# A change to a kernel

A Trainium2 kernel in raw Bass. Each change is traced through the code before it is run; then its result is given, and at the end why.

## The inputs

From the reference program:

~~~python
D_MODEL = 1024
BATCH = 1
SEQ = 256
DEPTH = 2
N_A_LAYERS = DEPTH // 2
N_B_LAYERS = DEPTH - N_A_LAYERS
N_DENSE = (DEPTH + 1) // 2
N_MOE = DEPTH // 2
CONV_K = 31
N_HEADS = 16
HEAD_DIM = D_MODEL // N_HEADS
MOBA_BLOCK = 256
MOBA_TOPK = 3
Q_CHUNK = 32
D_FF = ((8 * D_MODEL // 3 + 255) // 256) * 256
N_EXPERTS = 8
TOP_K_EXPERTS = 2
D_FF_EXPERT = 7 * D_MODEL // 2
ALPHA = (2.0 * DEPTH) ** 0.25
BETA = (8.0 * DEPTH) ** -0.25
LN_EPS = 1e-5
NEG_INF = -1e30
ADA_INIT = 0.5
DEPTH_2 = 1
CHUNK = 64
N_PREV_CHUNKS = 8
BAND = (N_PREV_CHUNKS + 1) * CHUNK
HEAD_DIM_2 = 64
N_HEADS_ATTN = 8
N_HEADS_RWKV = 8
D_ATTN = N_HEADS_ATTN * HEAD_DIM_2
D_RWKV = N_HEADS_RWKV * HEAD_DIM_2
REL_CLIP = 128
DECAY_LORA = 64
AAA_LORA = 64
MV_LORA = 32
GATE_LORA = 160
N_GROUPS = 4
EXPERTS_PER_GROUP = 8
N_EXPERTS_2 = N_GROUPS * EXPERTS_PER_GROUP
TOP_K_IN_GROUP = 2
D_EXPERT = 256
D_PLE = 256
DEEPNORM_ALPHA = (2 * DEPTH_2) ** 0.25
DEEPNORM_BETA = (8 * DEPTH_2) ** -0.25
Q0 = 0
def setup_inputs(seed=0):
    out = dict(first_inputs(seed))
    for name, value in second_inputs(seed + 1).items():
        if name != "x":
            out[name + "_2"] = value
    return out
def setup_inputs(seed=0):
    import zlib
    import numpy as np
    out = dict(_drawn_inputs(seed))
    spreads = {}
    factors = {'ada_b': 3.056,
     'conv_in_b': 4.486,
     'conv_dw_b': 4.397,
     'conv_norm_b': 5.362,
     'conv_out_b': 3.159,
     'kv_ada_b': 4.901,
     'router_b': 2.863,
     'rel_bias_2': 36.92,
     'decay_up_2': 7.658,
     'aaa_base_2': 6.919,
     'k_k_2': 54.183,
     'k_a_2': 8.0,
     'r_k_2': 3.43,
     'gn_g_2': 29.677,
     'gn_b_2': 38.956,
     'router_grp_bias_2': 8.0,
     'router_exp_bias_2': 21.713,
     'w_branch_attn_2': 2.682}
    for name, (base, spread) in spreads.items():
        noise = np.random.default_rng([zlib.crc32(name.encode()), seed]).standard_normal(out[name].shape)
        drawn = base * np.exp(spread * noise) if base else spread * noise
        out[name] = jnp.asarray(drawn.astype(out[name].dtype))
    for name, factor in factors.items():
        out[name] = (out[name] * factor).astype(out[name].dtype)
    return out
~~~

## The kernel

This version passes the check below. Parts that the changes do not touch are left out, as marked.

~~~python
import math
from contextlib import ExitStack
import concourse.bass as bass
from concourse import mybir
F32 = mybir.dt.float32
F32R = mybir.dt.float32r
I32 = mybir.dt.int32
ALU = mybir.AluOpType
ACT = mybir.ActivationFunctionType
AX = mybir.AxisListType.X
P = 128
UNIT = 2048
# ... lines 13 to 18 left out
class Tally:
# ... lines 20 to 22 left out
        self.banks, self.rot, self.occupant = {}, {}, {}
    def sem(self, name):
        if name not in self.sems:
            self.sems[name] = self.ctx.enter_context(self.nc.semaphore(name.replace(" ", "_")))
        return self.sems[name]
    def mark(self, label, sem, value):
        self.marks[label] = (sem, value)
    def at(self, label):
        if label not in self.marks and not self.known:
            return self.sem("stored"), 1
        sem, value = self.marks.get(label) or self.known[label]
        return self.sem(sem), value
class Engine:
    def __init__(self, tally, eng, name):
        self.t, self.eng, self.name = tally, eng, name
        self.stage = "start"
        self.last = None
    def tick(self, label=None):
        name = f"{self.name} {self.stage}"
        self.t.count[name] = self.t.count.get(name, 0) + 1
        self.last = (name, self.t.count[name])
        if label:
            self.t.mark(label, *self.last)
        return self.t.sem(name)
    def own(self):
        return self.t.sem(self.last[0]), self.last[1]
class Moe:
    def __init__(self, name, experts, together, first, groups, f):
        self.name, self.E, self.G, self.first, self.groups, self.f = name, experts, together, first, groups, f
# ... lines 52 to 61 left out
    at, n = {}, 0
# ... lines 63 to 68 left out
        at[name] = n
        n += rows
    return at, n
def block_pair(nc, A, out, known):
    D, S = 1024, A["x"].shape[1]
    KT, TT = D // P, S // P
# ... lines 75 to 87 left out
    def add(key, w, c0, cols=256, kt=KT, split=True, r0=0):
        src = w[r0:r0 + kt * P, c0:c0 + cols].rearrange("(k p) n -> p k n", p=P)
        units.append((key, split, kt, cols, src))
# ... lines 91 to 102 left out
        add(("conv g", j), w, D + 256 * j)
    ada(0, 2, 6)
    for j in range(4):
        add(("ada", 2, j), A["kv_ada_w"], 256 * j, split=False)
    for j in range(4):
        add(("conv_out", j), A["conv_out_w"][0], 256 * j)
    for j in range(4, 8):
        add(("ada", 2, j), A["kv_ada_w"], 256 * j, split=False)
    w13, w2 = A["ffn_w13"][0], A["ffn_w2"][0]
# ... lines 112 to 118 stand in the diff
    for j in range(NP):
        add(("ffn a", j), w13, 256 * j)
        add(("ffn b", j), w13, FF + 256 * j)
        if j:
            down(j - 1)
    down(NP - 1)
    ada(1, 1, 2)
    for j in range(4):
        add(("k", j), A["w_kv"], 256 * j)
# ... lines 128 to 184 left out
    at_unit = {u[0]: n for n, u in enumerate(units)}
# ... lines 186 to 192 left out
    with ExitStack() as ctx:
        T = Tally(nc, ctx, known)
        def sb(name, shape, dt=F32):
            return ctx.enter_context(nc.sbuf_tensor(name, shape, dt))
        raw_at = -(-nc.sbuf_base // 32) * 32
        ring_raw = sb("ring_raw", [P, RAW, UNIT])
        ring_hi = sb("ring_hi", [P, SPLIT, UNIT], F32R)
        ring_lo = sb("ring_lo", [P, SPLIT, UNIT], F32R)
# ... lines 201 to 207 stand in the diff
        GlF = nc.alloc_sbuf_tensor_at("GlF", [P, KT, S], F32, offset=g_at + 4 * KT * S)
        HhF = nc.alloc_sbuf_tensor_at("HhF", [P, KT, S], F32, offset=arena)
        HlF = nc.alloc_sbuf_tensor_at("HlF", [P, KT, S], F32, offset=arena + 4 * KT * S)
        tA, tB, tD, scr, tC = (sb(n, [P, KT, S]) for n in ("tA", "tB", "tD", "scr", "tC"))
        xg_hi = nc.alloc_sbuf_tensor_at("xg_hi", [P, 8, KT, P], F32R, offset=arena)
        xg_lo = nc.alloc_sbuf_tensor_at("xg_lo", [P, 8, KT, P], F32R, offset=arena + 4 * 8 * KT * P)
        cols = sb("cols", [P, KT, NROW])
        mods = sb("mods", [P, NV, KT])
# ... lines 216 to 235 left out
        before = sb("before", [P, P])
# ... lines 237 to 261 left out
        most = sb("most", [P, 2])
# ... lines 263 to 268 left out
        def weights(n):
            key, split, kt, c, _ = units[n]
            if split:
                s = split_before[n] % SPLIT
                return view(ring_hi, s, kt, c), view(ring_lo, s, kt, c)
            return view(ring_raw, n % RAW, kt, c), None
# ... lines 275 to 278 left out
        def take(pe, job, group="A"):
            i = T.rot.get(group, 0)
            T.rot[group] = i + 1
            b = GROUPS[group][i % len(GROUPS[group])]
            if T.occupant.get(b):
                pe.eng.wait_ge(*T.at("ev " + T.occupant[b]))
            T.occupant[b] = job
            T.banks[job] = b
            return bank[b]
        def ps(job):
            return bank[T.known.get("bank", {}).get(job, 0)]
# ... lines 290 to 348 left out
        def split_hi(act, upto):
            while nxt["act"] <= min(upto, len(units) - 1):
# ... lines 351 to 354 left out
                key, split, kt, c, _ = units[n]
# ... lines 356 to 363 left out
        def split_lo(dve, upto):
            while nxt["dve"] <= min(upto, len(units) - 1):
# ... lines 366 to 369 left out
                key, split, kt, c, _ = units[n]
# ... lines 371 to 382 left out
        def attention(pe, name, heads, Q, K, V, between=None):
# ... lines 384 to 405 left out
            def values(j):
# ... lines 407 to 410 left out
                for n in range(2):
                    h = 2 * j + n
                    mm(b[half(h)[1], 0:S], V[:, 0, 64 * h:64 * h + 64], prT[:, h % 3, 0:2 * P], start=True, stop=False,
                       skip_group_check=True)
                for n in range(2):
                    h = 2 * j + n
                    mm(b[half(h)[1], P:S], V[:, 1, 64 * h:64 * h + 64], prT[:, h % 3, 2 * P:3 * P], start=False,
                       stop=True, skip_group_check=True).then_inc(pe.tick(f"mm {name} o {h}"), 1)
# ... lines 419 to 428 left out
        def lora_pe(pe):
            mm = nc.tensor.matmul
            blk = lambda w, j, i: w[:, (2 * j + i) * P:(2 * j + i + 1) * P]
# ... lines 432 to 442 left out
        def gate_lora_pe(pe):
            mm = nc.tensor.matmul
            blk = lambda w, j, i: w[:, (2 * j + i) * P:(2 * j + i + 1) * P]
# ... lines 446 to 457 left out
        def head_sums_pe(pe, name, tile, ready):
            pe.eng.wait_ge(*T.at("head mask"))
            pe.eng.wait_ge(*T.at(ready))
# ... lines 461 to 465 left out
        def rwkv_pe(pe):
# ... lines 467 to 485 left out
            def tok(a):
                cs = slice(a * P, (a + 1) * P)
# ... lines 488 to 490 left out
            def outer(a, name, l, rr):
                cs = slice(a * P, (a + 1) * P)
# ... lines 493 to 552 left out
            def state_p(c):
# ... lines 554 to 556 left out
                for h in range(HEADS2):
                    r, i, _ = of_head(h)
# ... lines 559 to 561 left out
            def state_u(c):
                b0, _ = by_chunk(c)
# ... lines 564 to 573 left out
            def state_s(c):
                b0, _ = by_chunk(c)
# ... lines 576 to 587 left out
            def y_v(a):
# ... lines 589 to 591 left out
                for h in range(HEADS2):
                    mm(out_block(a, h), Vtok[:, a, 64 * h:64 * h + 64], ArkT[a][:, h, :], start=h < 2, stop=False,
                       skip_group_check=True)
            def y_s(c):
                _, t64 = by_chunk(c)
                a = c // 2
                pe.eng.wait_ge(*T.at(f"S {c}"))
                for h in range(HEADS2):
                    r, i, _ = of_head(h)
                    o = ps_y[a][r, i * P + 64 * (c % 2):i * P + 64 * (c % 2) + 64]
                    mm(o, Sc[r, i, :], rt_[r, i, t64], start=False, stop=False,
                       skip_group_check=True).then_inc(pe.tick(f"mm ys {c}"), 1)
            def y_u(a):
# ... lines 605 to 607 left out
                for h in range(HEADS2):
                    last = mm(out_block(a, h), U[:, 64 * h:64 * h + 64], ArbT[a][:, h, :], start=False, stop=True,
                              skip_group_check=True)
# ... lines 611 to 671 left out
        def shift_act(act):
            run = nc.scalar.activation
            act.eng.wait_ge(*T.at("mix 7"))
            run(tB[0:64, 7, :], tB[0:64, 4, :], ACT.Tanh).then_inc(act.tick("tanh w"), 1)
            run(tB[:, 5:7, :], tB[:, 5:7, :], ACT.Sigmoid).then_inc(act.tick("sigmoid g"), 1)
# ... lines 677 to 713 left out
        def rwkv_act(act):
# ... lines 715 to 761 left out
            run(gate_b[:, 0:4, :], gate_raw, ACT.Copy).then_inc(act.tick("gate raw"), 1)
# ... lines 763 to 785 left out
            act.eng.wait_ge(*T.at("gate raw"))
            for j in range(2):
                s = slice(4 * j, 4 * j + 4)
                run(gate_b[:, s, :], gate_b[:, s, :], ACT.Sigmoid).then_inc(act.tick("gate b"), 1)
# ... lines 790 to 795 left out
            for j in range(2):
                act.eng.wait_ge(*T.at(f"y out {j}"))
                s = slice(2 * j, 2 * j + 2)
                run(Hl[:, s, :], yw[:, s, :], ACT.Copy).then_inc(act.tick(f"hi wb {2 * j}"), 1)
# ... lines 800 to 808 left out
        def decay_dve(dve):
# ... lines 810 to 816 left out
            for k in range(4):
                for c in range(4):
                    cs = slice(64 * c, 64 * c + 64)
                    nc.vector.tensor_tensor_scan(uF[:, 256 * k + 64 * c:256 * k + 64 * c + 64],
                                                          ones[:, 0:64], wide[:, k, cs], 0.0, ALU.mult, ALU.add).then_inc(dve.tick(), 1)
# ... lines 822 to 868 left out
        def rwkv_dve(dve):
# ... lines 870 to 957 left out
            def y_lo(j):
                s, l = slice(2 * j, 2 * j + 2), slice(4 + 2 * j, 6 + 2 * j)
                dve.eng.wait_ge(*T.at(f"hi wb {2 * j}"))
                tt(Hl[:, l, :], yw[:, s, :], Hl[:, s, :].bitcast(F32), ALU.subtract).then_inc(dve.tick(f"lo wb {j}"), 1)
# ... lines 962 to 987 left out
        def tok_parts(m, j):
            s = (split_before[m.first] + 2) % SPLIT
            both = [ring[:, s, :].rearrange("p (a d) -> p a d", a=TT) for ring in (ring_hi, ring_lo)]
# ... lines 991 to 1000 left out
        def moe_pe(pe, m, H, counted=None):
# ... lines 1002 to 1065 left out
            def up(n, what, o):
# ... lines 1067 to 1072 left out
                wh, wl = (by_k(w) for w in halves(i))
# ... lines 1074 to 1079 left out
            def turn(n):
# ... lines 1081 to 1086 left out
                last.then_inc(pe.tick(f"mm {nm} turn {n}"), 1)
            def down(n):
# ... lines 1089 to 1097 left out
                for h, c in order:
                    i = m.unit(n, 4 + h)
                    wh, wl = (w.rearrange("p (k n) -> p k n", n=D) for w in halves(i))
                    o, ns = bank[DOWN + c][:, :], slice(512 * c, 512 * c + 512)
                    for k in range(2):
# ... lines 1103 to 1106 left out
                        last = mm(o, mh_hi[:, 2 * h + k, :], wl[:, k, ns], start=False, stop=end,
                                  skip_group_check=True)
                    if c:
                        finish(last, i, f"{nm} down {n}")
                    elif n == m.N - 1 and h:
                        last.then_inc(pe.tick(f"{nm} down half"), 1)
# ... lines 1113 to 1186 left out
        def moe_act(act, m, ahead=None, shifted=None):
# ... lines 1188 to 1193 left out
            def silu(n):
# ... lines 1195 to 1197 left out
                run(gate_act[n % 2], bank[gate_bank(n)][:, :], ACT.Silu).then_inc(act.tick(f"{nm} silu {n}"), 1)
            def turned(n):
                eng.wait_ge(*T.at(f"mm {nm} turn {n}"))
                run(mh_hi, bank[TURN][:, :].rearrange("p (k s) -> p k s", k=4), ACT.Copy)\
                    .then_inc(act.tick(f"{nm} turned_hi {n}"), 1)
            def y_hi(g):
                for c in range(2):
                    eng.wait_ge(*T.at(f"{nm} down half" if g == m.NG - 1 and c == 0 else f"{nm} down {(g + 1) * m.per - 1}"))
# ... lines 1206 to 1215 left out
            for j in range(4):
                act.eng.wait_ge(*T.at(f"mm {nm} tok {j}"))
                dst, _, src = tok_parts(m, j)
# ... lines 1219 to 1262 left out
        def moe_dve(dve, m, z, counted=None):
# ... lines 1264 to 1322 left out
            both = lambda t: t.unsqueeze(1).to_broadcast([P, TT, E])
# ... lines 1324 to 1328 left out
            tt(cum, cb[:, 0:2 * E].rearrange("p (a e) -> p a e", a=TT), both(off), ALU.add).then_inc(dve.tick(), 1)
            dve.eng.wait_ge(*dve.own())
            stt(has, cum, SLOTS - 0.5, sel[:, :, 0:E], ALU.is_lt, ALU.mult).then_inc(dve.tick(), 1)
            tt(slot, cum, both(first_slot[nm][:, :]), ALU.add).then_inc(dve.tick(), 1)
# ... lines 1333 to 1341 left out
            for hf in range(2):
                cs = slice(512 * hf, 512 * hf + 512)
                for a in range(TT):
                    ts(psel[:, a, cs], slots[:, cs], rmax[:, a, 7:8], None, ALU.is_equal).then_inc(dve.tick(), 1)
# ... lines 1346 to 1402 left out
            def hidden(n):
                eng.wait_ge(*T.at(f"{nm} silu {n}"))
                eng.wait_ge(*T.at(f"{nm} up {n} 3"))
                if n >= 2:
                    eng.wait_ge(*T.at(f"mm {nm} turn {n - 2}"))
                g, src = n // m.per, bank[value_bank(n)]
                w = 512 if m.G == 1 else 256
                for e in range(512 // w):
                    cs = slice(e * w, (e + 1) * w)
# ... lines 1412 to 1519 left out
        def rest_dve(dve, m, z, again=None):
# ... lines 1521 to 1524 left out
            with when_full(dve, m):
# ... lines 1526 to 1553 left out
                for k in range(KT):
                    z(k, tC[:, k, :]).then_inc(R("dve"), 1)
# ... lines 1556 to 1576 left out
        def conv_dve(dve, blocks, done, count=None):
            left = [(k, i) for i in range(TAPS) for k in blocks if (k, i) not in done][:count]
            for k, i in left:
# ... lines 1580 to 1582 left out
                else:
                    dve.eng.wait_ge(*done[k, i - 1])
                    ins = nc.vector.scalar_tensor_tensor(tA[:, k, :], uT[:, k, i:i + S],
# ... lines 1586 to 1611 left out
        def softmax_exp(act, name, heads, dst, between=None):
# ... lines 1613 to 1678 left out
        def _(eng):
# ... lines 1680 to 1684 left out
            def load(n):
                _, _, kt, c, src = units[n]
# ... lines 1687 to 1715 left out
            def spread():
                sp.eng.wait_ge(*T.at("m1 done"))
                sp.eng.wait_ge(*T.at("rel ready"))
# ... lines 1719 to 1777 left out
        def _(eng):
# ... lines 1779 to 1848 left out
            eng.tensor_copy(rel[:, 0:P - 1], rel[:, P - 1:P].to_broadcast([HEADS2, P - 1])).then_inc(pool.tick("rel ready"), 1)
# ... lines 1850 to 1868 left out
        def _(eng):
            pe = Engine(T, eng, "pe")
            mm = nc.tensor.matmul
            def ready(n):
                if units[n][1]:
                    pe.eng.wait_ge(T.sem("hi_done"), split_before[n] + 1)
                    pe.eng.wait_ge(T.sem("lo_done"), split_before[n] + 1)
                else:
                    landed(pe, n)
            def unit_end(ins, n, job=None):
                ins.then_inc(T.sem("unit_done"), 1)
                if job:
                    T.mark("mm " + job, "unit_done", done_at(n))
            def columns(key, job, Xh, Xl, fresh=None, group="A"):
                n = at_unit[key]
                kt, c = units[n][2], units[n][3]
                jobs = [job] if c <= 2 * P else [f"{job}.{i}" for i in range(c // (2 * P))]
                banks = [take(pe, i, group) for i in jobs]
                ready(n)
                wh, wl = weights(n)
                for blk in range(c // P):
                    o = banks[blk // 2][:, (blk % 2) * S:(blk % 2 + 1) * S]
                    for k in range(kt):
                        if fresh and blk == 0:
                            pe.eng.wait_ge(*T.at(f"hi {fresh} {k // 2 if fresh == 'convo' else k}"))
                            pe.eng.wait_ge(*T.at(f"lo {fresh} {k if fresh == 'a1 o' else k // 2}"))
                        cs = slice(blk * P, (blk + 1) * P)
                        mm(o, wh[:, k, cs], Xh[:, k, :], start=(k == 0), stop=False)
                        mm(o, wh[:, k, cs], Xl[:, k, :], start=False, stop=False)
                        last = mm(o, wl[:, k, cs], Xh[:, k, :], start=False, stop=(k == kt - 1))
                unit_end(last, n)
                for i in jobs:
                    T.mark("mm " + i, "unit_done", n + 1)
            def columns_by_block(named, Xh, Xl, fresh):
                ns = [at_unit[key] for key, _ in named]
                banks = [take(pe, job) for _, job in named]
                for k in range(KT):
                    pe.eng.wait_ge(*T.at(f"hi {fresh} {k // 2 if fresh == 'convo' else k}"))
                    pe.eng.wait_ge(*T.at(f"lo {fresh} {k // 2}"))
                    for n, b, (_, job) in zip(ns, banks, named):
                        if k == 0:
                            ready(n)
                        wh, wl = weights(n)
                        for blk in range(2):
                            o, cs = b[:, blk * S:(blk + 1) * S], slice(blk * P, (blk + 1) * P)
                            mm(o, wh[:, k, cs], Xh[:, k, :], start=(k == 0 and blk == 0), stop=False,
                               skip_group_check=True)
                            mm(o, wh[:, k, cs], Xl[:, k, :], start=False, stop=False, skip_group_check=True)
                            last = mm(o, wl[:, k, cs], Xh[:, k, :], start=False, stop=(k == KT - 1),
# ... lines 1918 to 1923 stand in the diff
                ready(n)
                wh, wl = weights(n)
                kt, c = units[n][2], units[n][3]
                for t in range(TT):
                    o = b[:, t * c:(t + 1) * c]
                    ts = slice(t * P, (t + 1) * P)
                    for k in range(kt):
                        mm(o, Xh[:, k, ts], wh[:, k, :], start=(k == 0), stop=False)
                        mm(o, Xl[:, k, ts], wh[:, k, :], start=False, stop=False)
                        last = mm(o, Xh[:, k, ts], wl[:, k, :], start=False, stop=(k == kt - 1))
                unit_end(last, n, job)
            to_turn = []
            def adaptive(l, j, turned):
                n = at_unit[("ada", l, j)]
                if j % 2 == 0:
                    take(pe, f"ada {l} {j // 2}")
                b = bank[T.banks[f"ada {l} {j // 2}"]]
                ready(n)
                w, _ = weights(n)
                for k in range(KT):
                    q = 32 * (k % 4)
                    last = mm(b[q:q + 32, (j % 2) * 256:(j % 2) * 256 + 256], cpad[:, k, :], w[:, k, :],
                              start=(k < 4), stop=(k >= 4), skip_group_check=True)
                unit_end(last, n, f"ada {l} {j // 2}" if j % 2 else None)
# ... lines 1948 to 1951 left out
            def turn_row(turned):
# ... lines 1953 to 1958 left out
                last.then_inc(pe.tick(f"mm turn {l} {p}"), 1)
            def transposes(job, pairs, group="A"):
                b = take(pe, job, group)
# ... lines 1962 to 1964 left out
            def keep_busy(n, group="A"):
# ... lines 1966 to 1968 left out
                for _ in range(n):
                    mm(bank[b][:, 0:P], ident[:, :], means[:, :], start=True, stop=True)
            pe.keep_busy = keep_busy
            def ln_stats(name, z, before=0, behind=0, order=range(KT), between=None, summed=False):
# ... lines 1973 to 1975 left out
                b = take(pe, "ln " + name)
                if summed:
                    pe.eng.wait_ge(*T.at(f"sum {name} 2"))
                    for k in range(2):
                        mm(b[:, 0:S], means[:, :], tC[:, k, :], start=(k == 0), stop=False)
# ... lines 1981 to 1990 left out
                b = take(pe, "lv " + name)
# ... lines 1992 to 2022 left out
            def conv_a_0(b, blk, k0):
                wh, wl = weights(at_unit["conv a", 0])
                o, cs = b[:, blk * S:(blk + 1) * S], slice(blk * P, (blk + 1) * P)
# ... lines 2026 to 2042 left out
            for j in range(4):
                if j:
                    columns(("conv a", j), f"conv a {j}", Hh, Hl)
                columns(("conv g", j), f"conv g {j}", Hh, Hl)
            b2 = take(pe, "turn rest", "B")
            rest = lambda l, p: b2[:, 4 * (p - 4):4 * (p - 4) + 4]
            for what, which in conv_order:
# ... lines 2050 to 2052 left out
                if what == "swap":
                    k = which
                    pe.eng.wait_ge(*T.at(f"ev dx {k}"))
                    mm(dw[:, 0:S], perm[:, :], swapped, start=False, stop=True, skip_group_check=True)\
# ... lines 2057 to 2059 left out
                if i == 0:
                    dw, dx = take(pe, f"dw {k}", "C"), take(pe, f"dx {k}", "C")
                    pe.eng.wait_ge(*T.at(f"ev conv a {k // 2}"))
                for tap in (i, i + 1):
# ... lines 2064 to 2066 left out
                    for r in range(2):
                        rows = slice(64 * r, 64 * r + 64)
                        at = rows if tap == i else slice(64 - 64 * r, 128 - 64 * r)
                        last = mm((dw if tap == i else dx)[at, 0:S], diag[k, tap][rows, :], uT[rows, k, tap:tap + S],
                                  start=(i == 0), stop=(tap + 2 > last_tap(k)), skip_group_check=True)
# ... lines 2072 to 2078 left out
            for j in range(4):
                if j:
                    columns(("conv_out", j), f"out0 {j}", Gh, Gl)
                else:
                    columns_by_block([(("conv_out", 0), "out0 0")], Gh, Gl, "convo")
                    b3 = take(pe, "turn kv", "B")
                    for _ in range(2):
# ... lines 2086 to 2089 left out
            pe.stage = "ffn"
            acc = []
            late = list(range(4))
            def turned(l, p):
                if p % 2 == 0:
                    take(pe, f"turn {l} {p // 2}", "C" if p == 10 else "A")
                return bank[T.banks[f"turn {l} {p // 2}"]][:, 4 * (p % 2):4 * (p % 2) + 4]
            def ffn_down(j):
                n = at_unit[("ffn2", j)]
                if j == 0:
                    acc.extend(take(pe, f"ffn acc {i}", "D") for i in range(4))
                pe.eng.wait_ge(*T.at(f"fh {j}"))
                pe.eng.wait_ge(*T.at(f"fl {j}"))
                ready(n)
                wh, wl = weights(n)
                for cb in range(KT):
                    cs = slice(cb * P, (cb + 1) * P)
                    o = acc[cb // 2][:, (cb % 2) * S:(cb % 2 + 1) * S]
                    for k in range(2):
                        g = 2 * (j % 4) + k
                        first = j == 0 and cb % 2 == 0 and k == 0
                        end = j == NP - 1 and k == 1
                        mm(o, wh[:, k, cs], Gh[:, g, :], start=first, stop=False, skip_group_check=True)
                        mm(o, wh[:, k, cs], Gl[:, g, :], start=False, stop=False, skip_group_check=True)
# ... lines 2114 to 2134 stand in the diff
            ln_stats("ln1", tA, between=lambda: adaptive(1, 6, None))
            adaptive(1, 7, None)
            turn_row(turned)
            turn_row(turned)
            keep_busy(8)
            pe.stage = "attn"
            columns_by_block([(("k", j), f"k {j}") for j in range(2)], Hh, Hl, "kv")
            for j in range(2, 4):
                columns(("k", j), f"k {j}", Hh, Hl)
            for j in range(4):
                rows_of(("v", j), f"v {j}", Hh, Hl)
            pe.eng.wait_ge(*T.at("Gh q"))
            pe.eng.wait_ge(*T.at("Gl q"))
            for j in range(4):
                columns(("q", j), f"q {j}", Gh, Gl)
# ... lines 2150 to 2154 left out
            attention(pe, "a1", HEADS, tD, tB, tC[:, :, :].rearrange("p (a k) t -> p a (k t)", a=TT), between)
            for j in range(4):
                columns(("wo", j), f"wo {j}", Hh, Hl, None if j else "a1 o")
# ... lines 2158 to 2169 left out
            columns_by_block([(("rw", j), f"rw {j}") for j in range(2)], Hh, Hl, "b2")
            for j in range(2, 8):
                columns(("rw", j), f"rw {j}", Hh, Hl)
            for j in range(2):
                rows_of(("v2", j), f"v2 {j}", Hh, Hl)
            lora_pe(pe)
            columns(("q2", 0), "q2 0", Hh, Hl)
            gate_lora_pe(pe)
            columns(("q2", 1), "q2 1", Hh, Hl)
            head_sums_pe(pe, "ss", norms, "k squared")
            for j in range(2):
                columns(("k2", j), f"k2 {j}", Hh, Hl)
            columns(("ga", 0), "ga 0", Hh, Hl)
            head_sums_pe(pe, "rk", wide, "r k")
            for j in range(1, 4):
                columns(("ga", j), f"ga {j}", Hh, Hl)
            def gate_unit(i):
                if i % 2 == 0 and i < 8:
                    columns(("gb", i // 2), f"gb {i // 2}", Hh, Hl)
# ... lines 2189 to 2192 left out
            for j in range(2):
                columns(("wa", j), f"wa {j}", Gh[:, 0:4, :], Gh[:, 4:8, :])
            for j in range(2):
                columns(("wb", j), f"wb {j}", Hl[:, 0:4, :], Hl[:, 4:8, :], None if j else "wb", "D")
            keep_busy(18)
            pe.eng.wait_ge(*T.at("Hh mix"))
            pe.eng.wait_ge(*T.at("Hl mix"))
            for j in range(4):
                columns(("w_out", j), f"w_out {j}", Hh, Gl)
# ... lines 2202 to 2208 left out
            def projected(i):
# ... lines 2210 to 2212 left out
                wh, wl = weights(n)
                for blk in (2 * i, 2 * i + 1):
                    o, cs = b[:, (blk % 2) * S:(blk % 2 + 1) * S], slice(blk * P, (blk + 1) * P)
# ... lines 2216 to 2239 left out
        def _(eng):
# ... lines 2241 to 2267 left out
            def row_out(l, p, ahead=2):
# ... lines 2269 to 2271 left out
                if n >= 3:
                    act.eng.wait_ge(*T.at("mm turn %d %d" % pairs[n - 3]))
# ... lines 2274 to 2277 left out
            run(cpad[:, :, 0], ps("ccol")[:, 0:KT], ACT.Silu).then_inc(act.tick("ev ccol"), 1)
# ... lines 2279 to 2336 left out
            for j in range(4):
                split_hi(act, at_unit[("conv g", j)] + 2)
                act.eng.wait_ge(*T.at(f"mm conv g {j}"))
                for b in range(2):
                    k = 2 * j + b
                    run(tC[:, k, :], ps(f"conv g {j}")[:, b * S:(b + 1) * S], ACT.Sigmoid,
                                 bias=col("conv_in_b", k, 1)).then_inc(act.tick(f"ev conv g {j}"), 1)
                T.mark(f"gate {j}", *act.last)
# ... lines 2345 to 2347 left out
            for j in range(4):
                act.eng.wait_ge(*T.at(f"normed conv {j}"))
                for k in (2 * j, 2 * j + 1):
                    run(tD[:, k, :], tA[:, k, :], ACT.Silu, bias=col("conv_norm_b", k),
# ... lines 2352 to 2358 left out
            def gated(l, v, key, job, bias=None):
                for j in range(4):
                    split_hi(act, at_unit[(key, j)] + 2)
                    if key == "wo" and j == 3:
# ... lines 2363 to 2365 left out
                    for b in range(2):
                        k = 2 * j + b
                        run(tB[:, k, :], ps(f"{job} {j}")[:, b * S:(b + 1) * S], ACT.Identity,
# ... lines 2369 to 2372 left out
            split_hi(act, at_unit[("ffn b", 0)])
            ln("ln0")
            affine_hi("ffnin", "ln0", Hh, range(0, 4))
            row_out(2, 2, 0)
            affine_hi("ffnin", "ln0", Hh, range(4, 6))
            row_out(2, 3, 0)
            affine_hi("ffnin", "ln0", Hh, range(6, KT))
            act.stage = "ffn"
            late = list(range(4))
# ... lines 2382 to 2400 stand in the diff
                                row_out(1, i // 2)
            split_hi(act, at_unit[("k", 1)])
            for i in range(4):
                act.eng.wait_ge(*T.at(f"ffn down {NP - 1}"))
                act.eng.wait_ge(*T.at("mods 0 5"))
                for b in range(2):
                    k = 2 * i + b
                    run(tB[:, k, :], ps(f"ffn acc {i}")[:, b * S:(b + 1) * S], ACT.Identity,
                                 scale=mod(0, 5, k)).then_inc(act.tick(f"ev ffn acc {i}"), 1)
                T.mark(f"gated ffn {i}", *act.last)
# ... lines 2411 to 2420 left out
            for j in range(4):
# ... lines 2422 to 2425 left out
                run(tB[:, 2 * j:2 * j + 2, :], ps(f"k {j}")[:, :].rearrange("p (k t) -> p k t", k=2),
                             ACT.Copy).then_inc(act.tick(f"ev k {j}"), 1)
                T.mark(f"a1 kT {j}", *act.last)
            V = tC[:, :, :].rearrange("p (a k) t -> p a (k t)", a=TT)
# ... lines 2430 to 2485 left out
            for key, dst, sc in (("q2", Q2, 0.125), ("k2", K2, 1.0)):
                for j in range(2):
                    split_hi(act, at_unit[(key, j)] + 2)
                    act.eng.wait_ge(*T.at(f"mm {key} {j}"))
                    run(dst[:, 2 * j:2 * j + 2, :],
                                 ps(f"{key} {j}")[:, :].rearrange("p (k t) -> p k t", k=2), ACT.Copy, scale=sc).then_inc(act.tick(f"ev {key} {j}"), 1)
# ... lines 2492 to 2562 left out
        def _(eng):
# ... lines 2564 to 2639 left out
            def sum_of_blocks(name, j):
                dve.eng.wait_ge(*dve.own())
                tt(tC[:, 0:2, :], tA[:, 0:2, :] if j == 1 else tC[:, 0:2, :], tA[:, 2 * j:2 * j + 2, :], ALU.add)\
                    .then_inc(dve.tick(f"sum {name} {j}"), 1)
            def residual(name, job, key, l=None):
                for j in range(4):
# ... lines 2646 to 2650 left out
                    for k in (2 * j, 2 * j + 1):
                        stt(tA[:, k, :], xT[:, k, :], ALPHA, tB[:, k, :], ALU.mult, ALU.add).then_inc(dve.tick(f"z {name} {k}"), 1)
# ... lines 2653 to 2663 left out
            def biased(job, vectors):
                for i, (l, v) in enumerate(vectors):
                    dve.eng.wait_ge(*T.at(f"mm turn {l} {2 * v + 1}"))
                for i, (l, v) in enumerate(vectors):
                    row = ROW["ada_b"] + VEC(l, v) if l < 2 else ROW["kv_ada_b"] + v
                    tt(mods[:, VEC(l, v), :], ps(job)[:, 8 * i:8 * i + 8], cols[:, :, row], ALU.add)\
                        .then_inc(dve.tick("ev " + job), 1)
                for l, v in vectors:
                    T.mark(f"mods {l} {v}", *dve.last)
            def first_half(h):
                for v in range(2):
                    dve.eng.wait_ge(*T.at(f"mm turn 0 {2 * v + h}"))
                for v in range(2):
                    s = slice(4 * h, 4 * h + 4)
                    tt(mods[:, VEC(0, v), s], ps(f"turn first {h}")[:, 4 * v:4 * v + 4],
                       cols[:, s, ROW["ada_b"] + VEC(0, v)], ALU.add).then_inc(dve.tick(f"ev turn first {h}"), 1)
# ... lines 2680 to 2682 left out
            for j in range(4):
# ... lines 2684 to 2690 left out
                s = slice(2 * j, 2 * j + 2)
                dve.eng.wait_ge(*T.at(f"hi conv {2 * j + 1}"))
                dve.eng.wait_ge(*dve.own())
                tt(Hl[:, s, :], tD[:, s, :], Hh[:, s, :].bitcast(F32), ALU.subtract).then_inc(dve.tick(f"lo conv {j}"), 1)
                if j == 1:
                    split_lo(dve, at_unit[("conv a", 0)])
            T.mark("Hl conv", *dve.last)
            done = {}
            for j in range(4):
                split_lo(dve, at_unit[("conv g", j)] + 2)
                dve.eng.wait_ge(*T.at(f"mm conv a {j}"))
                dve.eng.wait_ge(*T.at(f"gate {j}"))
                dve.eng.wait_ge(*T.at("u padded"))
                for b in range(2):
                    k = 2 * j + b
                    stt(uT[:, k, PAD:PAD + S], ps(f"conv a {j}")[:, b * S:(b + 1) * S],
                                 col("conv_in_b", k), tC[:, k, :], ALU.add, ALU.mult).then_inc(dve.tick(f"ev conv a {j}"), 1)
# ... lines 2708 to 2714 left out
            def in_conv_norm():
                split_lo(dve, at_unit[("conv_out", 0)])
                biased("turn rest", [(0, v) for v in range(2, 6)])
# ... lines 2718 to 2721 left out
            dve.eng.wait_ge(*T.at("mods 0 2"))
            tt(gb[:, :], cols[:, :, ROW["conv_out_b"]], mods[:, VEC(0, 2), :], ALU.mult).then_inc(dve.tick("gb"), 1)
            fold_in("ffnin")
            residual("ln0", "out0", "conv_out")
            ln("ln0", None, lambda: split_lo(dve, at_unit[("ffn b", 0)]), ("ffnin", tD, Hl, Hh))
            T.mark("Hl ffn", *dve.last)
            biased("turn kv", [(2, 0), (2, 1)])
            affine("ln_g", "ln_b", 0)
            dve.stage = "ffn"
            for j in range(NP + 1):
                if j < NP:
# ... lines 2733 to 2746 stand in the diff
                                ALU.subtract).then_inc(dve.tick(f"fl {j}"), 1)
            split_lo(dve, at_unit[("k", 1)])
            fold_in("kv")
            residual("ln1", "ffn", None)
            ln("ln1", low=("kv", tD, Hl, Hh))
            dve.stage = "attn"
            T.mark("Hl kv", *dve.last)
            biased("turn 1 1", [(1, 1)])
# ... lines 2755 to 2758 left out
            affine_lo("q", tB, Gl, Gh, range(0, 3))
            split_lo(dve, at_unit[("k", 3)])
            affine_lo("q", tB, Gl, Gh, range(3, 4))
# ... lines 2762 to 2764 left out
            for key in ("k", "v", "q"):
                for j in range(4):
                    split_lo(dve, at_unit[(key, j)] + (2 if key == "q" and j == 3 else 2))
            def between(i):
                if i >= 5 and (i - 5) % 4 == 0 and i <= 13:
                    v = 2 + (i - 5) // 4
                    biased(f"turn 1 {v}", [(1, v)])
                if i == 18:
                    split_lo(dve, at_unit[("wo", 0)])
            softmax_rest(dve, "a1", HEADS, lambda h, c0, w: (alibi[:, c0:c0 + w], 2.0 ** (-8.0 * (h + 1) / HEADS)), Hl, Hh, between)
            T.mark("Hl wo", *dve.last)
# ... lines 2776 to 2792 left out
            moe_dve(dve, m1, z_of_m1, lambda: biased("turn 1 5", [(1, 5)]))
# ... lines 2794 to 2796 left out
            ln("ln4", low=("b2", xT, Hl, Hh))
            T.mark("Hl b2", *dve.last)
# ... lines 2799 to 2801 left out
            for j in range(8):
# ... lines 2803 to 2807 left out
                d = (tA if j < 4 else tB)[:, k:k + w, :]
                tt(d, u[:, :, PAD - 1:PAD - 1 + S], u[:, :, PAD:PAD + S], ALU.subtract).then_inc(dve.tick(), 1)
                dve.eng.wait_ge(*dve.own())
                for i in range(w):
                    blk = 2 * j + i
                    mu = (col("tok_mix_2", blk) if blk < 8 else col("tok_mix_2", blk - 8, 1) if blk < 14
# ... lines 2814 to 2848 left out
            dve.eng.wait_ge(*T.at("gate a"))
# ... lines 2850 to 2857 left out
            dve.eng.wait_ge(*T.at("gate b"))
            for j in range(2):
                split_lo(dve, at_unit[("wb", j)] + 2)
                for i in range(2):
# ... lines 2862 to 2866 left out
                    tt(tC[:, k:k + 2, :], tC[:, k:k + 2, :], MA[:, k:k + 2, :], ALU.add).then_inc(dve.tick(f"f mix {2 * j + i}"), 1)
# ... lines 2868 to 2894 left out
            for j in range(4):
                split_lo(dve, at_unit[("pg", j)] + 2)
                dve.eng.wait_ge(*T.at(f"gate p {j}"))
# ... lines 2898 to 2902 left out
                for k in (2 * j, 2 * j + 1):
                    stt(tA[:, k, :], xT[:, k, :], ALPHA2, tB[:, k, :], ALU.mult, ALU.add).then_inc(dve.tick(f"z ln7 {k}"), 1)
# ... lines 2905 to 2915 left out
def kernel(**inputs):
# ... lines 2917 to 2928 left out
    _, known = program({})
    nc, _ = program(known)
    r = _run(nc, [arrays], core_ids=[0])
    return r.results[0]["out_0"]
~~~

## The check

Each version is built for the chip and then run in the instruction-level simulator with its race detector on. The run must end, and the outputs must be finite and agree with the reference within bounds. A version can fail by a data race, a semaphore race, a deadlock, NaN or inf, wrong values, a read of memory that it has not written, or a refusal by the build. The simulator fills memory that was never written with NaN and refuses most reads of bytes that still belong to an earlier tile. The race detector takes semaphore waits and drains, with what follows from them, as order. Queue order serves between TensorE's matmuls and transposes, except in the row-tile case below; on another engine it does not order a compute instruction's write after an earlier compute instruction's read, whatever the distance. It also counts as data races, when nothing orders them, two engines on one PSUM bank and 32-partition quadrant, reads included; two matmuls from different row tiles of one tiling mode into one bank and quadrant; and two Pool instructions in which different Q7 cores both read or both write the same 16 partitions, the cores being counted from each operand's start partition. A wait on an engine's compute instruction covers its earlier compute instructions. Most reads of SBUF or PSUM bytes last written under another tensor's name are refused, padding included.

## Change 1, to the kernel above

~~~diff
--- before.py
+++ after.py
@@ -112,7 +112,7 @@
     late = [("ada", 1, j) for j in range(4)]
     def down(j):
         add(("ffn2", j), w2, 0, D, 2, r0=256 * j)
-        for _ in range(3):
+        for _ in range(4):
             if late:
                 key = late.pop(0)
                 add(key, A["ada_w"][1], 256 * key[2], split=False)
@@ -201,7 +201,8 @@
         bank = [ctx.enter_context(nc.psum_tensor(f"bank{i}", [P, 512], F32)) for i in range(8)]
         xT = sb("xT", [P, KT, S])
         arena = nc.sbuf_base
-        Hh, Hl = sb("Hh", [P, KT, S], F32R), sb("Hl", [P, KT, S], F32R)
+        Hboth = sb("Hboth", [P, 2, KT, S], F32R)
+        Hh, Hl = Hboth[:, 0, :, :], Hboth[:, 1, :, :]
         g_at = nc.sbuf_base
         Gh, Gl = sb("Gh", [P, KT, S], F32R), sb("Gl", [P, KT, S], F32R)
         GhF = nc.alloc_sbuf_tensor_at("GhF", [P, KT, S], F32, offset=g_at)
@@ -1918,6 +1919,21 @@
                                       skip_group_check=True)
                         if k == KT - 1:
                             unit_end(last, n, job)
+            def stacked(key, job):
+                n = at_unit[key]
+                banks = [take(pe, f"{job}.{blk}") for blk in range(2)]
+                ready(n)
+                wh, wl = weights(n)
+                for blk in range(2):
+                    o, cs = banks[blk], slice(blk * P, (blk + 1) * P)
+                    both = o[:, :].rearrange("p (i t) -> p i t", i=2)
+                    for k in range(KT):
+                        mm(both, wh[:, k, cs], Hboth[:, :, k, :], start=(k == 0), stop=False, skip_group_check=True)
+                        last = mm(o[:, 0:S], wl[:, k, cs], Hh[:, k, :], start=False, stop=(k == KT - 1),
+                                  skip_group_check=True)
+                    if blk == 0:
+                        last.then_inc(pe.tick(f"mm {job}.0"), 1)
+                unit_end(last, n, f"{job}.1")
             def rows_of(key, job, Xh, Xl):
                 n = at_unit[key]
                 b = take(pe, job)
@@ -2114,21 +2130,23 @@
                         last = mm(o, wl[:, k, cs], Gh[:, g, :], start=False, stop=end, skip_group_check=True)
                 unit_end(last, n)
                 T.mark(f"ffn down {j}", "unit_done", n + 1)
-                for _ in range(3):
+                for _ in range(4):
                     if late:
                         adaptive(1, late.pop(0), turned)
                         if not late:
                             turn_row(turned)
             for j in range(NP):
                 if j:
-                    columns(("ffn a", j), f"ffn a {j}", Hh, Hl)
+                    stacked(("ffn a", j), f"ffn a {j}")
                 else:
                     columns_by_block([(("ffn a", 0), "ffn a 0")], Hh, Hl, "ffnin")
                     for _ in range(2):
                         turn_row(lambda l, p: b3[:, 4 * p:4 * p + 4])
-                columns(("ffn b", j), f"ffn b {j}", Hh, Hl)
                 if j:
+                    stacked(("ffn b", j), f"ffn b {j}")
                     ffn_down(j - 1)
+                else:
+                    columns(("ffn b", j), f"ffn b {j}", Hh, Hl)
             ffn_down(NP - 1)
             adaptive(1, 4, None)
             adaptive(1, 5, None)
@@ -2382,19 +2400,22 @@
             for j in range(NP + 1):
                 if j < NP:
                     split_hi(act, at_unit[("ffn b", j)] + 2)
-                    act.eng.wait_ge(*T.at(f"mm ffn a {j}"))
-                    if j >= 4:
-                        act.eng.wait_ge(*T.at(f"fh {j - 4}"))
-                        act.eng.wait_ge(*T.at(f"fl {j - 4}"))
-                    run(tB[:, 2 * (j % 4):2 * (j % 4) + 2, :],
-                                 ps(f"ffn a {j}")[:, :].rearrange("p (k t) -> p k t", k=2), ACT.Silu).then_inc(act.tick(f"ev ffn a {j}"), 1)
+                    g = 2 * (j % 4)
+                    if j:
+                        act.eng.wait_ge(*T.at(f"sum ffn a {j}"))
+                        run(tB[:, g:g + 2, :], tB[:, g:g + 2, :], ACT.Silu).then_inc(act.tick(f"gate ffn {j}"), 1)
+                    else:
+                        act.eng.wait_ge(*T.at(f"mm ffn a {j}"))
+                        run(tB[:, g:g + 2, :], ps(f"ffn a {j}")[:, :].rearrange("p (k t) -> p k t", k=2), ACT.Silu)\
+                            .then_inc(act.tick(f"ev ffn a {j}"), 1)
+                        T.mark(f"gate ffn {j}", *act.last)
                     act.eng.wait_ge(*T.at(f"f ffn {j}"))
                     if j >= 4:
                         act.eng.wait_ge(*T.at(f"ffn down {j - 4}"))
                     g = 2 * (j % 4)
                     run(Gh[:, g:g + 2, :], tC[:, g:g + 2, :], ACT.Copy).then_inc(act.tick(f"fh {j}"), 1)
                 if j:
-                    for _ in range(3):
+                    for _ in range(4):
                         if late:
                             i = late.pop(0)
                             if i % 2:
@@ -2733,14 +2754,26 @@
                     split_lo(dve, at_unit[("ffn b", j)] + 2)
                     if j == 3:
                         biased("turn 1 0", [(1, 0)])
-                    dve.eng.wait_ge(*T.at(f"mm ffn b {j}"))
-                    dve.eng.wait_ge(*T.at(f"ev ffn a {j}"))
-                    if j >= 4:
-                        dve.eng.wait_ge(*T.at(f"fh {j - 4}"))
-                        dve.eng.wait_ge(*T.at(f"ffn down {j - 4}"))
                     g = 2 * (j % 4)
-                    tt(tC[:, g:g + 2, :], tB[:, g:g + 2, :],
-                                ps(f"ffn b {j}")[:, :].rearrange("p (k t) -> p k t", k=2), ALU.mult).then_inc(dve.tick(f"ev ffn b {j}"), 1)
+                    def sums(job, dst):
+                        for i in range(2):
+                            b = ps(f"{job}.{i}")
+                            dve.eng.wait_ge(*T.at(f"mm {job}.{i}"))
+                            tt(dst[:, g + i, :], b[:, 0:S], b[:, S:2 * S], ALU.add)\
+                                .then_inc(dve.tick(f"ev {job}.{i}"), 1)
+                            T.mark(f"sum {job}", *dve.last)
+                    if j:
+                        sums(f"ffn a {j}", tB)
+                        sums(f"ffn b {j}", tC)
+                        dve.eng.wait_ge(*T.at(f"gate ffn {j}"))
+                        dve.eng.wait_ge(*dve.own())
+                        tt(tC[:, g:g + 2, :], tB[:, g:g + 2, :], tC[:, g:g + 2, :], ALU.mult).then_inc(dve.tick(), 1)
+                    else:
+                        dve.eng.wait_ge(*T.at(f"mm ffn b {j}"))
+                        dve.eng.wait_ge(*T.at(f"gate ffn {j}"))
+                        tt(tC[:, g:g + 2, :], tB[:, g:g + 2, :],
+                           ps(f"ffn b {j}")[:, :].rearrange("p (k t) -> p k t", k=2), ALU.mult)\
+                            .then_inc(dve.tick(f"ev ffn b {j}"), 1)
                     T.mark(f"f ffn {j}", *dve.last)
                     dve.eng.wait_ge(*T.at(f"fh {j}"))
                     tt(Gl[:, g:g + 2, :], tC[:, g:g + 2, :], Gh[:, g:g + 2, :].bitcast(F32),
~~~

### Trace

1. The diff, in order.
   - Unit list: `down(j)` now appends up to 4 `late` units, so all of `("ada",1,0..3)` follow `("ffn2",0)`.
   - `Hboth` [P,2,KT,S] F32R replaces `Hh` and `Hl`, which become views of it.
   - New PE helper `stacked`: two group A banks per unit, jobs `{job}.0` and `{job}.1`.
   - PE `ffn_down`: up to 4 adaptives per call.
   - PE loop: `stacked` for ffn a and ffn b when `j` > 0.
   - ACT: Silu in place on `tB` after `sum ffn a j`, marks `gate ffn j`, up to 4 `late` entries taken per iteration; the waits on `fh`/`fl {j-4}` go.
   - DVE: `sums` adds the two halves of each bank, then multiplies; the waits on `fh {j-4}` and `ffn down {j-4}` go.

2. Unit order against PE order. The list runs a0, b0, a1, b1, ffn2 0, ada 1 0..3, a2, b2, ffn2 1. PE at j=1 runs a1, b1, `ffn_down(0)`, then adaptive 0..3, then `turn_row`; then a2. The orders agree for j=0, 1, 2 and at the end (`ffn_down(NP - 1)`, NP = 2816/256 = 11).

3. `Hboth` layout. `arena = nc.sbuf_base` is taken just before it. Its bytes per partition are 2·8·256·4 = 16384, with `Hh` at 0 and `Hl` at 8192 = 4·KT·S. `HlF` at `arena + 4 * KT * S` still coincides with `Hl`, and `g_at` is unchanged. Both views carry one tensor name. There is no space growth.

4. `stacked` matmuls. `both` is [P,2,256], 512 fp32 columns, one 2 KiB bank. The moving operand `Hboth[:, :, k, :]` has dims 128, 2, 256 with step 2048 within the partition, so partitions come from dim 0 alone. The first has `start=(k == 0)` and clears the bank's bits; later ones accumulate, and `wl` adds into columns 0:S only. The halves hold wh·Hh + wl·Hh and wh·Hl. The sum is the old result. Each bank holds one group, so no other group's bits are cleared.

5. Removed waits: can DVE overwrite `tB` for j=4 while slot 0 is still in use? The product of j=0 reads it; DVE in j=0 waits `fh 0`, and ACT issued that after waiting `f ffn 0`, the product. Later own waits cover the rest. `tC` slot 0 is read by the `fh 0` copy (waited) and by the `fl 0` subtract, which precedes the instruction in `dve.eng.wait_ge(*dve.own())` of j=1. `Gl` slot 0 at j=4 needs `ffn down 0`: ACT waits it before `fh 4`, and DVE waits `fh 4` before the subtract. Those lines close the removed waits.

6. New chain at j=1: DVE sums a1 into `tB`, ACT waits `sum ffn a 1`, Silu, `gate ffn 1`; DVE waits that and its own sums, then multiplies. `T.mark(f"sum {job}", *dve.last)` ends on the second block, covering both. No cycle here alone.

7. `sums` operands: `tt(dst[:, g + i, :], b[:, 0:S], b[:, S:2 * S], ALU.add)`. Both inputs are in PSUM. The Trainium skill's PSUM page says a VectorE instruction may take at most one tensor input from PSUM; given two, the second reads as zeros with no error. By that page the wh·Hl term would be lost. This is an illegal operand pair. Whether a builder check refuses it is not shown, and the error would be only the low part of the activations.

8. Banks during ffn. `ffn_down(0)` takes `ffn acc 0..3` from group D; they accumulate together until ACT evacuates them after `ffn down {NP - 1}`, so they need four distinct banks. There are 8 banks in all. Group A cannot overlap them, since a group A take would wait for `ev ffn acc`, which comes only after the last down. `GROUPS` is left out, but A therefore has at most 4 banks.

9. Where is `turn 1 0` taken? `turned(l, p)` takes it for p=0 from group A (`"C" if p == 10 else "A"`). Adaptives 0..3 and the single closing `turn_row` make turns (1,0) and (1,1). The inner lines of `adaptive` are left out, but one `turn_row` call cannot serve both rows, so the p=0 turn falls within this run of adaptives or at its end at the latest. Either way it is in `ffn_down(0)`, before a2.

10. When is that bank released? Only by `ev turn 1 0`, ticked in `biased("turn 1 0", [(1, 0)])`, under `if j == 3:` in the DVE loop. The diff leaves that placement alone.

11. Rotation by hand, A of 4 banks, `turn 1 0` at index t. If no A take lies between it and a2: a2.0 at t+1, a2.1 at t+2, b2.0 at t+3, b2.1 at t+4, the same bank. If `ada 1 1` is taken after it, b2.0 is t+4 instead. With fewer banks the collision is sooner. In all cases a take no later than `ffn b 2.1` executes `pe.eng.wait_ge(*T.at("ev turn 1 0"))`. In `stacked` both takes precede every matmul of the unit, so no b2 matmul is issued.

12. Does DVE reach j=3 without b2? In iteration j=2, `sums("ffn b 2", tC)` waits `mm ffn b 2.0`, which PE increments after block 0 of b2. PE waits for DVE's j=3 `biased`; DVE waits for PE's b2. This is a cycle. Does ACT break it? It waits `f ffn 2` at j=2, which DVE has not produced, and it does not tick `ev turn 1 0`.

13. Would one bank per job have had the same cycle? With one bank per job and the new count of 4 adaptives per call, a2, b2, a3, b3 follow the turn, so the fourth take is at b3 or, with one more intervening take, a3. DVE at j=3 runs `biased` before waiting on b3, and its j=2 work needs only a2 and b2. With 4 adaptives per call, which puts the turn before a2, the cycle comes from doubling the takes.

14. The other waits around adaptives: PE's turn of (1,1) needs ACT's `row_out(1, 1)`, issued at ACT j=1 after `fh 1`, which depends only on a1 and b1. That wait is satisfiable, so execution does reach j=2.

15. Weighing. The cycle at j=2 is met on every schedule, long before outputs can be compared. The two-PSUM-input add is a second fault, perhaps a build refusal, otherwise a value error that is never compared. The forecast is that PE stops at a take for `ffn b 2` and the run hangs.

Verdict before the run: it deadlocks (chance of passing: 3 in 100).

### Result

The version was refused by the build.

~~~text
AssertionError: tensor_tensor: in0 and in1 cannot both be in PSUM; an instruction reads at most one non-scalar input from PSUM (copy one to SBUF first)
  line 2961, in program: return nc, block_pair(nc, A, out, known)
  line 2583, in block_pair: @block.vector
  line 2766, in _: sums(f"ffn a {j}", tB)
  line 2762, in sums: tt(dst[:, g + i, :], b[:, 0:S], b[:, S:2 * S], ALU.add)\
~~~

## Trying a fix

Step 7 found it: line 2762 in sums gives tensor_tensor in0 `b[:, 0:S]` and in1 `b[:, S:2 * S]`, both PSUM; line 2766 is the ffn a call. One half must enter SBUF first. The cycle of steps 10 to 12 is cured with it.

~~~diff
--- before.py
+++ after.py
@@ -2752,7 +2752,7 @@
             for j in range(NP + 1):
                 if j < NP:
+                    if j == 2:
+                        biased("turn 1 0", [(1, 0)])
                     split_lo(dve, at_unit[("ffn b", j)] + 2)
-                    if j == 3:
-                        biased("turn 1 0", [(1, 0)])
                     g = 2 * (j % 4)
                     def sums(job, dst):
@@ -2760,5 +2760,7 @@
                             b = ps(f"{job}.{i}")
                             dve.eng.wait_ge(*T.at(f"mm {job}.{i}"))
-                            tt(dst[:, g + i, :], b[:, 0:S], b[:, S:2 * S], ALU.add)\
+                            nc.vector.tensor_copy(dst[:, g + i, :], b[:, 0:S]).then_inc(dve.tick(), 1)
+                            dve.eng.wait_ge(*dve.own())
+                            tt(dst[:, g + i, :], dst[:, g + i, :], b[:, S:2 * S], ALU.add)\
                                 .then_inc(dve.tick(f"ev {job}.{i}"), 1)
                             T.mark(f"sum {job}", *dve.last)
~~~

The copy puts one half in `dst`; the own wait orders it before an add with one PSUM input, whose `ev` tick still frees the bank. At j=2 `biased` needs only turns fed by ACT's j=1 work, so PE gets its bank before b2 stalls. Ahead of `split_lo` it cannot wait behind a ring slot held by a2 or b2. Left-out rotation, ring depths and `adaptive` lines remain the risk; a pass is likelier than not. Chance of passing: 70 in 100.

The patched version passed the check.

The run confirms that the build accepts the new add and that the outputs agree, though not on a chip. The patch cures the fault and keeps the stacked matmuls. It adds one copy and one wait per block, and `split_lo` at `j == 2` now waits behind the turns. The moved `biased` was not tested alone, so "is cured with it" is unproven for the cycle. The printed lines show no other such pair.

## Why change 1 failed

A VectorE instruction takes at most one tensor input from PSUM. The limit stands in the Trainium skill's PSUM page, and the builder asserts it while the vector block is traced.

Before the change these lines kept to it: the product read the gate from `tB` in SBUF and only the value from `ps(f"ffn b {j}")`, and PE itself accumulated the parts of each sum in one set of columns. `stacked` leaves two partial sums for DVE to join, and both lie in the bank that `ps` returns.

On a chip. The build refuses this version, so no program exists and nothing reaches a chip.

The trace in hindsight. Step 7 reached the cause and called it "an illegal operand pair". Its sentence "Whether a builder check refuses it is not shown" left the outcome open. The false step is 15, which ranked the pair second, kept the refusal only as a "perhaps", and forecast that the run hangs. A refusal at build comes before any wait executes, so an operand rule that is broken for certain and that the builder asserts had to be ranked ahead of schedules.

The cycle of steps 9 to 12 was not run. By its count, with at most four banks in group A, a take up to `ffn b 2.1` returns to the bank of `turn 1 0`, while `ev turn 1 0` is ticked only at `j == 3`. The count rests in part on left-out lines, `GROUPS` and the inside of `adaptive`. The patched version has `biased` first in the `j == 2` iteration, before any wait on a unit of that iteration. Its pass agrees with the reading but does not prove that the old placement hangs.

To carry over. When a change makes VectorE combine two parts of a matmul result, check where each tensor operand lives. Two PSUM inputs to one `tensor_tensor` are refused at build, and that ranks ahead of any deadlock or value error in the same change.
